# A change to a kernel

A Trainium2 kernel in raw Bass. Each change is traced through the code before it is run; then its result is given, and at the end why.

## The inputs

From the reference program:

~~~python
D_MODEL = 1024
BATCH = 1
SEQ = 512
DEPTH = 2
N_EVEN = (DEPTH + 1) // 2
N_ODD = DEPTH // 2
EPS = 1e-6
NEG_INF = -1e30
A_GROUPS = 4
A_GROUP_DIM = 128
A_CHUNK = 128
A_WIDTH = A_GROUPS * A_GROUP_DIM
B_HEADS = 8
B_KV_HEADS = 2
B_HEAD_DIM = 64
B_WIDTH = B_HEADS * B_HEAD_DIM
B_KV_WIDTH = B_KV_HEADS * B_HEAD_DIM
CMP_BLOCK = 32
CMP_STRIDE = 16
CMP_HIDDEN = 128
SLC_BLOCK = 64
SLC_TOPK = 16
WINDOW = 512
Q_BLOCK = 128
N_BRANCH = 3
MIX_WIDTH = A_WIDTH + B_WIDTH
EVEN_IN = 2 * A_WIDTH + B_WIDTH + 6 * B_KV_WIDTH + N_BRANCH * B_HEADS
EVEN_SPLITS = [int(c) for c in np.cumsum([A_WIDTH, A_WIDTH, B_WIDTH] + [B_KV_WIDTH] * 6)]
C_HEADS = 8
C_HEAD_DIM = 128
C_WIDTH = C_HEADS * C_HEAD_DIM
C_CHUNK = 64
ODD_IN = 4 * C_WIDTH
P_HEADS = 8
P_QDIM = 256
P_NKEYS = 128
P_TOPK = 16
P_EXPERTS = P_NKEYS * P_NKEYS
P_TOK_BLOCK = 128
kernel_name = "hybrid_gmlp_nsa_hgrn2_peer"
_drawn_inputs = setup_inputs
def setup_inputs(seed: int = 0) -> dict:
    key = jax.random.key(seed)
    ks = jax.random.split(key, 24)
    nrm = lambda k, shape, sc: jax.random.normal(k, shape, jnp.float32) * sc
    gain = lambda k, shape: 1.0 + 0.02 * jax.random.normal(k, shape, jnp.float32)
    return {
        "x": nrm(ks[0], (BATCH, SEQ, D_MODEL), 1.0),
        "norm_mix": gain(ks[1], (DEPTH, D_MODEL)),
        "norm_ffn": gain(ks[2], (DEPTH, D_MODEL)),
        "final_norm": gain(ks[3], (D_MODEL,)),
        "even_w_in": nrm(ks[4], (N_EVEN, D_MODEL, EVEN_IN), D_MODEL ** -0.5),
        "gmlp_ln_w": gain(ks[5], (N_EVEN, A_WIDTH)),
        "gmlp_w_s": nrm(ks[6], (N_EVEN, A_GROUPS, A_CHUNK, A_CHUNK), A_CHUNK ** -0.5),
        "gmlp_b_s": gain(ks[7], (N_EVEN, A_GROUPS, A_CHUNK)),
        "nsa_cmp_pos": nrm(ks[8], (N_EVEN, CMP_BLOCK, B_HEAD_DIM), 0.1),
        "nsa_ck_w1": nrm(ks[9], (N_EVEN, CMP_BLOCK * B_HEAD_DIM, CMP_HIDDEN), (CMP_BLOCK * B_HEAD_DIM) ** -0.5),
        "nsa_ck_w2": nrm(ks[10], (N_EVEN, CMP_HIDDEN, B_HEAD_DIM), CMP_HIDDEN ** -0.5),
        "nsa_cv_w1": nrm(ks[11], (N_EVEN, CMP_BLOCK * B_HEAD_DIM, CMP_HIDDEN), (CMP_BLOCK * B_HEAD_DIM) ** -0.5),
        "nsa_cv_w2": nrm(ks[12], (N_EVEN, CMP_HIDDEN, B_HEAD_DIM), CMP_HIDDEN ** -0.5),
        "even_w_out": nrm(ks[13], (N_EVEN, MIX_WIDTH, D_MODEL), MIX_WIDTH ** -0.5),
        "odd_w_in": nrm(ks[14], (N_ODD, D_MODEL, ODD_IN), D_MODEL ** -0.5),
        "hgrn_lower_bounds": nrm(ks[15], (DEPTH, C_WIDTH), 0.1),
        "hgrn_norm_w": gain(ks[16], (N_ODD, C_WIDTH)),
        "odd_w_out": nrm(ks[17], (N_ODD, C_WIDTH, D_MODEL), C_WIDTH ** -0.5),
        "peer_w_q": nrm(ks[18], (DEPTH, D_MODEL, P_HEADS * P_QDIM), D_MODEL ** -0.5),
        "peer_keys": nrm(ks[19], (DEPTH, P_HEADS, 2, P_NKEYS, P_QDIM // 2), (P_QDIM // 2) ** -0.5),
        "peer_u": nrm(ks[20], (DEPTH, P_EXPERTS, D_MODEL), D_MODEL ** -0.5),
        "peer_v": nrm(ks[21], (DEPTH, P_EXPERTS, D_MODEL), P_HEADS ** -0.5),
    }
def setup_inputs(seed=0):
    import zlib
    import numpy as np
    out = dict(_drawn_inputs(seed))
    spreads = {}
    factors = {'final_norm': 3.001, 'gmlp_ln_w': 2.728, 'hgrn_lower_bounds': 4.699, 'hgrn_norm_w': 3.397}
    for name, (base, spread) in spreads.items():
        noise = np.random.default_rng([zlib.crc32(name.encode()), seed]).standard_normal(out[name].shape)
        drawn = base * np.exp(spread * noise) if base else spread * noise
        out[name] = __import__('jax').numpy.asarray(drawn.astype(out[name].dtype))
    for name, factor in factors.items():
        out[name] = (out[name] * factor).astype(out[name].dtype)
    return out
~~~

## The kernel

This version passes the check below. Parts that the changes do not touch are left out, as marked.

~~~python
import concourse.bass as bass
from concourse import mybir
from contextlib import ExitStack
D_MODEL = 1024
SEQ = 512
DEPTH = 2
P = 128
TB = SEQ // P
KC = D_MODEL // P
EPS = 1e-6
NEG = -1e30
A_GROUPS = 4
B_HEADS = 8
HD = 64
CMP_BLOCK = 32
CMP_STRIDE = 16
N_CMP = (SEQ - CMP_BLOCK) // CMP_STRIDE + 1
W_EVEN = 2328
TM_UV = 1024
TM_ALL = 1304
C_HEADS = 8
LEVELS = 7
P_HEADS = 8
TOPK = 16
NKEYS = 128
ROW = 2 * D_MODEL
NBUF = 8
EARLY = 2
class Event:
    def __init__(self, sem, prime=2):
        self.sem, self.prime = sem, prime
    def at(self, n):
        return n + self.prime + 1
class Chain:
    def __init__(self, eng, sem):
        self.eng, self.sem, self.n = eng, sem, 0
    def __call__(self, ins):
        self.n += 1
        ins.then_inc(self.sem, 1)
        self.eng.wait_ge(self.sem, self.n)
    def reset(self):
        self.eng.sem_clear(self.sem)
        self.n = 0
def build(nc, x, wcol_mix, w_ffn, w_fin, w_even, ln_w, ws_t, b_s, pos, ck1, ck2, cv1, cv2, w_out_e,
          w_odd, lbs, hg_w, w_out_o, w_q, keys, uv, out):
    fp32 = mybir.dt.float32
    u32 = mybir.dt.uint32
    i32 = mybir.dt.int32
    ALU = mybir.AluOpType
    ACT = mybir.ActivationFunctionType
    AXX = mybir.AxisListType.X
    ds = bass.ds
    with ExitStack() as ctx:
        def sb(name, shape, dt=fp32):
            return ctx.enter_context(nc.sbuf_tensor(name, shape, dt))
        def sem(name):
            return ctx.enter_context(nc.semaphore(name))
        events = []
        def event(name, prime=2):
            e = Event(sem(name), prime)
            events.append(e)
            return e
        RA = sb("region_a", [P, KC * W_EVEN])
        RG = sb("region_g", [P, NBUF * ROW])
        RH = sb("region_h", [P, KC * SEQ])
        RC = sb("region_c", [P, 5632])
        X = sb("x_res", [P, TB + 1, D_MODEL])
        ident_z = sb("ident_z", [P, 2 * P])
        ident = ident_z[:, 0:P]
        alibi = sb("alibi", [P, SEQ])
        level_mask = sb("level_mask", [P, LEVELS + 1, P], i32)
        iota16 = sb("iota16", [P, TOPK])
        scan_keep = alibi
        half = sb("half", [P, 8])
        final_rstd = sb("final_rstd", [P, TB])
# ... lines 76 to 78 left out
        PS = ctx.enter_context(nc.psum_tensor("ps", [P, 8, 512], fp32))
        def carve(region, at, *shape):
            n = 1
            for s in shape:
                n *= s
            v = region[:, at:at + n]
            if len(shape) == 2:
                v = v.rearrange("p (a b) -> p a b", a=shape[0])
            if len(shape) == 3:
                v = v.rearrange("p (a b c) -> p a b c", a=shape[0], b=shape[1])
            return v
        def taker(region, start=0):
            at = [start]
            def take(*shape):
                n = 1
                for s in shape:
                    n *= s
                v = carve(region, at[0], *shape)
                at[0] += n
                assert at[0] <= region.shape[1], (at[0], region.shape)
                return v
            return take
        hT = carve(RH, 0, KC, SEQ)
        We = carve(RA, 0, KC, W_EVEN)
        tg = taker(RG)
        w_out_sb = tg(KC, D_MODEL)
        mixT = tg(KC, SEQ)
        qT = tg(4, SEQ)
# ... lines 107 to 145 left out
        slab = carve(RG, 0, 2, KC * 512)
        wo_odd = carve(RG, 0, KC, D_MODEL)
        og = taker(RG, 8192 + KC * SEQ)
        qs, kk, bb, fg, gs, iS, sigm, ob = (og(SEQ) for _ in range(8))
# ... lines 150 to 162 left out
        lbraw = sb("lbraw", [P, 2, 8])
        wq = carve(RA, 0, KC, 2 * D_MODEL)
        keysT = carve(RA, KC * 2 * D_MODEL, 2 * P_HEADS, NKEYS)
        gath = carve(RG, 0, NBUF, ROW)
        th = taker(RH)
        XN = th(D_MODEL)
        XN2 = th(D_MODEL)
        hTb = th(KC, P)
        wrow = th(D_MODEL)
        tp = taker(RC)
        diag = tp(NBUF, P)
        q_sb = tp(2, P)
        qT_sb = tp(2, P)
        s1 = tp(2, P)
        s2 = tp(2, P)
        cand = tp(2 * P)
        cand2 = tp(2 * P)
        oneh = tp(2, TOPK, TOPK)
        vtop = tp(2, TOPK)
        itop = tp(2, TOPK).bitcast(u32)
        itopf = tp(2, TOPK)
        best = tp(TOPK)
        bpos = tp(TOPK).bitcast(u32)
        bij = tp(2, TOPK).bitcast(u32)
        bijf = tp(2, TOPK)
        esel = tp(2, TOPK)
        experts = sb("experts", [P, 2 * TOPK], u32)
        gexp = tp(TOPK)
        gate = sb("gate", [P, 2, TOPK])
        gstat = sb("gstat", [P, 4])
        dots = tp(2 * TOPK)
        gact = tp(2 * TOPK)
        wts = tp(2 * TOPK)
        rsb = sb("rsb", [P, 1])
        wfin = level_mask[:].rearrange("p a b -> p (a b)").bitcast(fp32)
        primed = sem("primed")
        consts = sem("consts")
        pool_chain, dve_chain, act_chain = sem("pool_chain"), sem("dve_chain"), sem("act_chain")
        half_set = sem("half_set")
        x_in = [sem(f"x_in{tb}") for tb in range(TB)]
        fm_in, tm_in, wcol_in = sem("fm_in"), sem("tm_in"), sem("wcol_in")
        small_in, w1_in, wout_in = sem("small_in"), sem("w1_in"), sem("wout_in")
        dup_in = sem("dup_in")
        wq_in, ffn_in, lb_in = sem("wq_in"), sem("ffn_in"), sem("lb_in")
        slab_in = [sem("slab_in0"), sem("slab_in1")]
        fin_in, stored = sem("fin_in"), sem("stored")
        xss_ready, xrs_ready = event("xss_ready"), event("xrs_ready")
        ss_ready, rs_ready = event("ss_ready"), event("rs_ready")
        xn_ready, xT_done, hT_ready = event("xn_ready"), event("xT_done"), event("hT_ready")
        fm_done, fm_out = event("fm_done"), event("fm_out")
        tv_done, v_out = event("tv_done"), event("v_out")
        tm_done, uv_out, vsw_out = event("tm_done"), event("uv_out"), event("vsw_out")
        ln_ss, ln_rs, ln_done = event("ln_ss"), event("ln_rs"), event("ln_done")
        mix_done, a_ready, aT_done, aT_out = event("mix_done"), event("a_ready"), event("aT_done"), event("aT_out")
        posb_done, posb_out, hid_done, hid_out, cmp_done, cmp_out = (
            event(n) for n in ("posb_done", "posb_out", "hid_done", "hid_out", "cmp_done", "cmp_out"))
        q_staged, gate_sig = event("q_staged"), event("gate_sig")
        sc_done, z_ready, ec_ready, pc_ready, p_ready, pT_done, pT_out, pv_done, o_ready = (
            event(n) for n in ("sc_done", "z_ready", "ec_ready", "pc_ready", "p_ready", "pT_done", "pT_out",
                               "pv_done", "o_ready"))
        oT_done, oT_out = event("oT_done"), event("oT_out")
        cs_done, pcT_done, pcT_out = event("cs_done"), event("pcT_done"), event("pcT_out")
        wo_done, wo_out = event("wo_done"), event("wo_out")
        pr_done = event("pr_done")
        sig_ready, fg_ready, lf_ready, dd_ready, e_ready, qe_ready, ke_ready, lv_out = (
            event(n) for n in ("sig_ready", "fg_ready", "lf_ready", "dd_ready", "e_ready", "qe_ready",
                               "ke_ready", "lv_out"))
        lv_done = event("lv_done", 4)
        og_final = event("og_final")
        i_out, kds_ready, ebe_ready, kd_ready, kdT_done, kdT_out, kv_done, s_ready, oi_done, osq_ready = (
            event(n) for n in ("i_out", "kds_ready", "ebe_ready", "kd_ready", "kdT_done", "kdT_out", "kv_done",
                               "s_ready", "oi_done", "osq_ready"))
        oss_ready, ors_ready, og_ready, ogT_done, ogT_out = (
            event(n) for n in ("oss_ready", "ors_ready", "og_ready", "ogT_done", "ogT_out"))
        qk_ready, ig_free = event("qk_ready"), event("ig_free")
        pxn_ready, pxT_done, pxT_out = event("pxn_ready"), event("pxT_done"), event("pxT_out")
        rq_done, rq_out, rqT_done, rqT_out, rs_done, rs_out = (
            event(n) for n in ("rq_done", "rq_out", "rqT_done", "rqT_out", "rs_done", "rs_out"))
        routed, gexp_in, gexp_out = event("routed"), event("gexp_in"), event("gexp_out")
        dots_ready, diag_ready = event("dots_ready"), event("diag_ready")
        slot_done = event("slot_done", NBUF)
        acc_done, acc_out = event("acc_done"), event("acc_out")
        gathered = [sem(f"gathered{i}") for i in range(NBUF)]
        block = ctx.enter_context(nc.Block())
        def after(eng, ev, n):
            v = ev.at(n)
            if isinstance(v, int):
                eng.wait_ge(ev.sem, v)
            else:
                r = eng.to_reg(v)
                eng.wait_ge(primed, 1)
                eng.wait_ge(ev.sem, r)
        def reached(eng, s, v):
            if isinstance(v, int):
                eng.wait_ge(s, v)
            else:
                r = eng.to_reg(v)
                eng.wait_ge(primed, 1)
                eng.wait_ge(s, r)
        def bc(ap, n):
            shape = list(ap.shape)
            return ap.unsqueeze(len(shape)).broadcast_to(shape + [n])
        def bmid(ap, n):
            return ap.unsqueeze(1).broadcast_to([ap.shape[0], n, ap.shape[1]])
        def v3(ap, a):
            return ap.rearrange("p (a b) -> p a b", a=a)
        UNITS = 8
        def unit(i):
            return i // 2, i % 2
        OUT_BANKS = (0, 6, 0, 2)
        LAYER_SLOTS = TB * P_HEADS * TOPK
        LAYER_UNITS = TB * P_HEADS
# ... lines 275 to 327 left out
        def _(pool):
# ... lines 329 to 336 left out
            def inverse_root(src, dst, n, count):
                link(g.tensor_scalar(dst, src, 1.0 / count, EPS, ALU.mult, ALU.add))
                link(g.tensor_tensor(dst, dst, half[:, 0:n], ALU.pow))
# ... lines 340 to 378 left out
            def peer(layer):
# ... lines 380 to 383 left out
                def gathers(up):
                    for e in range(2):
                        after(pool, routed, up * 2 + (e + layer * (LAYER_UNITS + 1)))
                        for k in range(TOPK):
                            after(pool, slot_done, up * (2 * TOPK) + (e * TOPK + k - NBUF + layer * LAYER_SLOTS))
                            g.indirect_dma_start(
                                out=gath[:, k % NBUF, :], out_offset=None, in_=tab,
                                in_offset=bass.IndirectOffsetOnAxis(
                                    ap=experts[:, e * TOPK + k:e * TOPK + k + 1], axis=0),
                            ).then_inc(gathered[k % NBUF], 16)
                pool.wait_ge(wo_done.sem, wo_done.at(layer * TB + TB - 1))
                gathers(0)
# ... lines 396 to 425 left out
        def _(act):
# ... lines 427 to 430 left out
            for ch in range(8):
                act.wait_ge(fm_done.sem, fm_done.at(ch))
                dst = qT[:, ch, :] if ch < 4 else (kvc[:, ch - 4, :] if ch < 6 else kT[:, ch - 6, :])
                a.activation(dst, PS[:, 6 + ch % 2, :], ACT.Copy).then_inc(fm_out.sem, 1)
            def gmlp_out(tb):
                act.wait_ge(aT_done.sem, aT_done.at(tb))
                a.activation(mixT[:, 0:4, tb * P:(tb + 1) * P], v3(PS[:, 7, :], 4), ACT.Copy).then_inc(aT_out.sem, 1)
            for tb in range(TB):
                act.wait_ge(tv_done.sem, tv_done.at(tb))
# ... lines 440 to 446 left out
                a.activation(vsw[:, tb, :, :], PS[:, 3 * (tb % 2) + 2, 0:256].rearrange("p (a b) -> p a b", a=2),
                             ACT.Copy)
                a.activation(gates[:, tb, :], PS[:, 3 * (tb % 2) + 2, 256:280], ACT.Copy).then_inc(vsw_out.sem, 1)
                if tb == 0:
                    act.wait_ge(posb_done.sem, posb_done.at(0))
                    link(a.activation(posb[:], PS[:, 6, 0:2], ACT.Copy))
                    act.wait_ge(hid_done.sem, hid_done.at(0))
                    for kv in range(2):
# ... lines 455 to 457 left out
                    act.wait_ge(cmp_done.sem, cmp_done.at(0))
                    a.activation(kcmp[:], PS[:, 3, 0:N_CMP], ACT.Copy)
                    a.activation(vcmp[:], PS[0:N_CMP, 4, 0:2 * HD], ACT.Copy).then_inc(cmp_out.sem, 1)
            act.wait_ge(vsw_out.sem, vsw_out.at(TB - 1))
            link(a.activation(gates.rearrange("p a b -> p (a b)"), gates.rearrange("p a b -> p (a b)"), ACT.Sigmoid))
            act.sem_inc(gate_sig.sem, 1)
            gmlp_out(TB - 1)
            with act.Fori(0, 4) as c:
                after(act, sc_done, c * UNITS - 1)
                i = a.activation(qst, qT[:, ds(c, 1), :].rearrange("p a b -> p (a b)"), ACT.Copy)
                i.then_inc(q_staged.sem, 1)
                after(act, z_ready, c * (UNITS + 1))
                a.activation(pc.rearrange("p a b c -> p (a b c)"), pc.rearrange("p a b c -> p (a b c)"), ACT.Exp,
                             scale=0.125).then_inc(ec_ready.sem, 1)
                def exps(i):
                    qb, e = unit(i)
                    par, nk = i % 2, (qb + 1) * P
                    after(act, z_ready, c * (UNITS + 1) + (i + 1))
                    after(act, pT_done, c * UNITS + (i - 2))
                    for br in range(2):
                        last = a.activation(ps_[:, par, br * SEQ:br * SEQ + nk], zs[:, par, br * SEQ:br * SEQ + nk],
                                            ACT.Exp, bias=nmax[:, par, br:br + 1], scale=0.125,
                                            accum_out=sums[:, par, br:br + 1])
                    last.then_inc(p_ready.sem, 1)
                exps(0)
                after(act, pcT_done, c)
                a.activation(pcT[:, :, :, :].rearrange("p a b c -> p a (b c)"),
                             PS[0:N_CMP, 6:8, :], ACT.Copy).then_inc(pcT_out.sem, 1)
                for i in range(UNITS):
                    qb, e = unit(i)
                    par, nk = i % 2, (qb + 1) * P
                    after(act, pT_done, c * UNITS + i)
                    after(act, pv_done, c * UNITS + (i - 2))
                    a.activation(pTs[:, par, :].rearrange("p (a b) -> p a b", a=2)[:, :, 0:nk], PS[:, 4:6, 0:nk],
                                 ACT.Copy).then_inc(pT_out.sem, 1)
                    if i + 1 < UNITS:
                        exps(i + 1)
                after(act, oT_done, c)
                a.activation(mixT[:, ds(c + 4, 1), :].rearrange("p a b -> p (a b)"), PS[:, 4, :],
                             ACT.Copy).then_inc(oT_out.sem, 1)
            def peer(layer):
                U0, S0, B0 = layer * LAYER_UNITS, layer * LAYER_SLOTS, layer * (TB + 1)
                Q0, R0 = layer * (LAYER_UNITS + 2), layer * (LAYER_UNITS + 1)
                def soft(r):
                    after(act, gexp_in, r)
                    a.activation(gexp, best, ACT.Exp, bias=gstat[:, 0:1],
                                 accum_out=gstat[:, 1:2]).then_inc(gexp_out.sem, 1)
                def weigh(e, k, slot):
                    q = e * TOPK + k
                    after(act, dots_ready, slot)
                    link(a.activation(gact[:, q:q + 1], dots[:, q:q + 1], ACT.Gelu_apprx_tanh))
                    link(a.activation(wts[:, q:q + 1], gact[:, q:q + 1], ACT.Copy, scale=gate[:, e, k:k + 1]))
                    after(act, slot_done, slot - NBUF)
                    a.activation(diag[:, k % NBUF, :], ident, ACT.Copy,
                                 scale=wts[:, q:q + 1]).then_inc(diag_ready.sem, 1)
                def queries_out(r):
                    after(act, rq_done, r)
                    a.activation(q_sb, v3(PS[:, 4, 0:256], 2), ACT.Copy).then_inc(rq_out.sem, 1)
                def transposed_queries_out(r):
                    after(act, rqT_done, r)
                    a.activation(qT_sb, v3(PS[:, 5, 0:256], 2), ACT.Copy).then_inc(rqT_out.sem, 1)
                link.reset()
                act.wait_ge(pxT_done.sem, pxT_done.at(B0))
                for j in range(2):
                    i = a.activation(hTb[:, 4 * j:4 * j + 4, :], v3(PS[:, 2 + j, :], 4), ACT.Copy)
                i.then_inc(pxT_out.sem, 1)
                queries_out(Q0)
                transposed_queries_out(Q0)
                soft(R0)
                queries_out(Q0 + 1)
                transposed_queries_out(Q0 + 1)
                def pair(b, u, last):
                    for e in range(2):
                        after(act, routed, u + (e + R0))
                        for k in range(TOPK):
                            weigh(e, k, u * TOPK + (e * TOPK + k + S0))
                            if last and e == 0 and k == 0:
                                after(act, pxT_done, b + (B0 + 1))
                                after(act, rq_done, u + (Q0 + 1))
                                for j in range(2):
                                    i = a.activation(hTb[:, 4 * j:4 * j + 4, :], v3(PS[:, 2 + j, :], 4), ACT.Copy)
                                i.then_inc(pxT_out.sem, 1)
                            if k == 3:
                                soft(u + (e + 1 + R0))
                            if k == 6:
                                queries_out(u + (e + 2 + Q0))
                            if k == 8:
                                transposed_queries_out(u + (e + 2 + Q0))
                        link.reset()
                with act.Fori(0, TB) as b:
                    with act.Fori(0, P_HEADS // 2 - 1) as hp:
                        pair(b, b * P_HEADS + hp * 2, False)
                    pair(b, b * P_HEADS + (P_HEADS - 2), True)
            peer(0)
# ... lines 552 to 554 left out
            def sigmoids(h):
                after(act, pr_done, h)
                a.activation(sigm, PS[:, 1, :], ACT.Sigmoid)
                a.activation(dE[:, 0, :], PS[:, 0, :], ACT.Sigmoid).then_inc(sig_ready.sem, 1)
                gi = PS[:, 2:4, :].rearrange("p a (b c) -> p (a b) c", b=2)
                a.activation(v3(iS, 4), gi[:, :, 0:P], ACT.Copy)
                a.activation(v3(dE[:, 1, :], 4), gi[:, :, P:2 * P], ACT.Sigmoid).then_inc(i_out.sem, 1)
            def head_pair(hp, final):
                for e in range(2):
# ... lines 564 to 572 left out
                    after(act, kdT_done, h)
                    a.activation(kdT, PS[:, 6, :], ACT.Copy).then_inc(kdT_out.sem, 1)
                    after(act, oi_done, h)
                    a.activation(v3(eb, 4), v3(PS[:, 6, :], 4), ACT.Square).then_inc(osq_ready.sem, 1)
                    if not (final and e == 1):
                        sigmoids(h + 1)
                    after(act, ogT_done, h)
                    a.activation(mixT[:, ds(h, 1), :].rearrange("p a b -> p (a b)"), PS[:, 7, :],
                                 ACT.Copy).then_inc(ogT_out.sem, 1)
            sigmoids(0)
            with act.Fori(0, C_HEADS // 2 - 1) as hp:
                head_pair(hp, False)
            head_pair(C_HEADS // 2 - 1, True)
            peer(1)
        @block.vector
        def _(dve):
# ... lines 589 to 616 left out
            for tb in range(TB):
# ... lines 618 to 626 left out
                dve.wait_ge(ln_rs.sem, ln_rs.at(tb))
                v.tensor_tensor(v3(gvn, 4), v3(gvn, 4), bc(rstd[:, 4:8], P), ALU.mult).then_inc(ln_done.sem, 1)
                dve.wait_ge(mix_done.sem, mix_done.at(tb))
                dve.wait_ge(uv_out.sem, uv_out.at(tb))
# ... lines 631 to 651 left out
                def biased(i):
                    qb, e = unit(i)
                    par, nk = i % 2, (qb + 1) * P
                    after(dve, sc_done, c * UNITS + i)
                    after(dve, p_ready, c * UNITS + (i - 2))
                    z = zs[:, par, :].rearrange("p (a b) -> p a b", a=2)[:, :, 0:nk]
                    link(v.scalar_tensor_tensor(z, bmid(alibi[:, SEQ - nk:SEQ], 2), slope[:, e:e + 1],
                                                PS[:, 2 * par:2 * par + 2, 0:nk], ALU.mult, ALU.add))
                    link(v.tensor_reduce(nmax[:, par, :], z, AXX, ALU.max))
                    link(v.tensor_scalar(nmax[:, par, :], nmax[:, par, :], -0.125, None, ALU.mult))
                    dve.sem_inc(z_ready.sem, 1)
# ... lines 663 to 693 left out
            def final_norm(b):
                v.scalar_tensor_tensor(X[:, b, :], X[:, b, :], final_rstd[:, b:b + 1], wfin, ALU.mult, ALU.mult
                                       ).then_inc(og_final.sem, 1)
            def residual(layer, tb, mark):
                dve.wait_ge(wo_done.sem, wo_done.at(layer * TB + tb))
                p = OUT_BANKS[tb]
                link(v.tensor_tensor(X[:, tb, :].rearrange("p (a b) -> p a b", a=2),
                                     X[:, tb, :].rearrange("p (a b) -> p a b", a=2), PS[:, p:p + 2, :], ALU.add))
                dve.sem_inc(wo_out.sem, 1)
                link(v.tensor_tensor_reduce(out=XN, in0=X[:, tb, :], in1=X[:, tb, :], scale=1.0,
                                            scalar=0.0, op0=ALU.mult, op1=ALU.add, accum_out=stat[:, tb:tb + 1]))
                if mark:
                    dve.sem_inc(ss_ready.sem, 1)
            def peer(layer):
                U0, S0, B0 = layer * LAYER_UNITS, layer * LAYER_SLOTS, layer * (TB + 1)
                Q0, R0 = layer * (LAYER_UNITS + 2), layer * (LAYER_UNITS + 1)
                residual(layer, 0, True)
                dve.wait_ge(ffn_in, 16 * (layer + 1))
                dve.wait_ge(rs_ready.sem, rs_ready.at(3 * layer))
                def prologue(b):
                    link(v.tensor_copy(rsb[:], rstd[:, ds(b, 1)]))
                    link(v.scalar_tensor_tensor(XN2, X[:, ds(b, 1), :].rearrange("p a d -> p (a d)"), rsb[:], wrow,
                                                ALU.mult, ALU.mult))
                    dve.sem_inc(pxn_ready.sem, 1)
                def first8(vals, idx, src):
                    link(v.max(vals[:, 0:8], src))
                    link(v.max_index(idx[:, 0:8], vals[:, 0:8], src))
                def without8(vals, src, spare):
                    link(v.match_replace(spare, vals[:, 0:8], src, -3e38))
                def next8(vals, idx, spare):
                    link(v.max(vals[:, 8:16], spare))
                    link(v.max_index(idx[:, 8:16], vals[:, 8:16], spare))
                def scores_in(r):
                    after(dve, rs_done, r)
                    link(v.tensor_copy(s1, v3(PS[:, 6, 0:256], 2)))
                    dve.sem_inc(rs_out.sem, 1)
                    first8(vtop[:, 0, :], itop[:, 0, :], s1[:, 0, :])
                def scores_1():
                    without8(vtop[:, 0, :], s1[:, 0, :], s2[:, 0, :])
                    next8(vtop[:, 0, :], itop[:, 0, :], s2[:, 0, :])
                def scores_2():
                    first8(vtop[:, 1, :], itop[:, 1, :], s1[:, 1, :])
                    without8(vtop[:, 1, :], s1[:, 1, :], s2[:, 1, :])
                def scores_3():
                    next8(vtop[:, 1, :], itop[:, 1, :], s2[:, 1, :])
                    link(v.tensor_copy(itopf, itop))
                def sums_of_pairs():
                    link(v.tensor_tensor(v3(cand, TOPK), bc(vtop[:, 0, :], TOPK), bmid(vtop[:, 1, :], TOPK), ALU.add))
                    link(v.max(best[:, 0:8], cand))
                def best_1():
                    link(v.max_index(bpos[:, 0:8], best[:, 0:8], cand))
                    without8(best, cand, cand2)
                def best_2():
                    next8(best, bpos, cand2)
                    link(v.tensor_scalar(gstat[:, 0:1], best[:, 0:1], -1.0, None, ALU.mult))
                    dve.sem_inc(gexp_in.sem, 1)
                def places():
                    link(v.tensor_scalar(bij[:, 0, :], bpos, 4, None, ALU.logical_shift_right))
                    link(v.tensor_scalar(bij[:, 1, :], bpos, 15, None, ALU.bitwise_and))
                    link(v.tensor_copy(bijf, bij))
                def looked_up(p):
                    oh = oneh[:, p, :, :]
                    link(v.tensor_tensor(oh, bc(bijf[:, p, :], TOPK), bmid(iota16[:], TOPK), ALU.is_equal))
                    link(v.tensor_tensor(oh, oh, bmid(itopf[:, p, :], TOPK), ALU.mult))
                    link(v.tensor_reduce(esel[:, p, :], oh, AXX, ALU.add))
                def gates_of(e, r, slots):
                    link(v.scalar_tensor_tensor(experts[:, e * TOPK:(e + 1) * TOPK], esel[:, 0, :], float(NKEYS),
                                                esel[:, 1, :], ALU.mult, ALU.add))
                    after(dve, gexp_out, r)
                    link(v.reciprocal(gstat[:, 2:3], gstat[:, 1:2]))
                    after(dve, diag_ready, slots)
                    link(v.tensor_scalar(gate[:, e, :], gexp, gstat[:, 2:3], None, ALU.mult))
                    dve.sem_inc(routed.sem, 1)
                link(v.tensor_copy(rsb[:], rstd[:, 0:1]))
                link(v.scalar_tensor_tensor(XN2, X[:, 0, :], rsb[:], wrow, ALU.mult, ALU.mult))
                dve.sem_inc(pxn_ready.sem, 1)
                residual(layer, 1, False)
                scores_in(Q0)
                scores_1()
                scores_2()
                scores_3()
                sums_of_pairs()
                best_1()
                best_2()
                places()
                looked_up(0)
                looked_up(1)
                gates_of(0, R0, S0 - 1)
                residual(layer, 2, False)
                residual(layer, 3, True)
                scores_in(Q0 + 1)
                scores_1()
                scores_2()
                scores_3()
                link.reset()
                def dot_product(u, e, k):
                    buf = k % NBUF
                    rounds = TOPK // NBUF
                    reached(dve, gathered[buf], u * (16 * rounds) + 16 * (rounds * (U0 + e) + k // NBUF + 1))
                    q = e * TOPK + k
                    v.tensor_tensor_reduce(out=gath[:, buf, 0:D_MODEL], in0=gath[:, buf, 0:D_MODEL], in1=XN,
                                           scale=1.0, scalar=0.0, op0=ALU.mult, op1=ALU.add,
                                           accum_out=dots[:, q:q + 1]).then_inc(dots_ready.sem, 1)
                def pair(b, u, first, last):
                    for e in range(2):
                        for k in range(TOPK):
                            if not (first and e == 0 and k < EARLY):
                                dot_product(u, e, k)
                            if last and e == 0 and k == 0:
                                dve.wait_ge(rs_ready.sem, rs_ready.at(1 + 3 * layer))
                                prologue(b + 1)
                            if k == 0:
                                sums_of_pairs()
                            if k == 1:
                                best_1()
                            if k == 2:
                                best_2()
                            if k == 3:
                                places()
                            if k == 4:
                                looked_up(0)
                            if k == 5:
                                looked_up(1)
                            if k == 6:
                                gates_of(1 - e, u + (e + 1 + R0), u * TOPK + (e * TOPK + S0 - 1))
                            if k == 12:
                                scores_in(u + (e + 2 + Q0))
                            if k == 13:
                                scores_1()
                            if k == 14:
                                scores_2()
                            if k == 15:
                                scores_3()
                        link.reset()
                def one_block(b, final):
                    pair(b, b * P_HEADS, True, False)
                    with dve.Fori(1, P_HEADS // 2 - 1) as hp:
                        pair(b, b * P_HEADS + hp * 2, False, False)
                    pair(b, b * P_HEADS + (P_HEADS - 2), False, True)
                    if not final:
                        link(v.tensor_copy(XN, XN2))
                        for k in range(EARLY):
                            dot_product(b * P_HEADS + P_HEADS, 0, k)
                    if final and layer == DEPTH - 1:
                        dve.wait_ge(fin_in, 16)
                        dve.wait_ge(rs_ready.sem, rs_ready.at(5))
                        for done in range(TB - 1):
                            final_norm(done)
                    after(dve, acc_done, b + layer * TB)
                    xb = X[:, ds(b, 1), :].rearrange("p a (c d) -> p (a c) d", c=2)
                    link(v.tensor_tensor(v3(XN2, 2), xb, PS[:, 0:2, :], ALU.add))
                    dve.sem_inc(acc_out.sem, 1)
                    link(v.tensor_copy(xb, v3(XN2, 2)))
                    link(v.tensor_tensor_reduce(out=XN2, in0=XN2, in1=XN2, scale=1.0, scalar=0.0, op0=ALU.mult,
                                                op1=ALU.add, accum_out=rsb[:]))
                    link(v.tensor_copy(stat[:, ds(b, 1)], rsb[:]))
                    link.reset()
                link(v.tensor_copy(XN, XN2))
                for k in range(EARLY):
                    dot_product(0, 0, k)
                link.reset()
                with dve.Fori(0, TB - 1) as b:
                    one_block(b, False)
                dve.sem_inc(ss_ready.sem, 1)
                one_block(TB - 1, True)
                dve.sem_inc(ss_ready.sem, 1)
            peer(0)
            dve.wait_ge(rs_ready.sem, rs_ready.at(2))
            normed_transposed(1)
            link(v.memset(scan_keep[:], 1.0))
            link(v.memset(v3(scan_keep[:], TB)[:, :, 0:1], 0.0))
            link(v.memset(attn, 0.0))
            link(v.memset(qE, 0.0))
            link(v.memset(kE, 0.0))
            dve.wait_ge(lf_ready.sem, lf_ready.at(0))
            dve.wait_ge(lb_in, 16)
            link(v.tensor_scalar(lb[:, 1, :], lb[:, 0, :], -1.0, 1.0, ALU.mult, ALU.add))
            link.reset()
            with dve.Fori(0, C_HEADS // 2) as hp:
                for e in range(2):
# ... lines 874 to 876 left out
                    after(dve, sig_ready, h)
                    link(v.tensor_scalar(fg, sigm, lbst[:, 1, 0:1], lbst[:, 0, 0:1], ALU.mult, ALU.add))
                    link(v.tensor_scalar(kk, fg, -1.0, 1.0, ALU.mult, ALU.add))
                    link(v.tensor_scalar(fg, fg, 2.0 ** -63, None, ALU.max))
                    dve.sem_inc(fg_ready.sem, 1)
                    link(v.tensor_tensor(qs, PS[:, 0, :], dE[:, 0, :], ALU.mult))
                    dve.sem_inc(qk_ready.sem, 1)
                    after(dve, lf_ready, h + 1)
                    link(v.tensor_tensor_scan(bb, scan_keep[:], bb, 0.0, ALU.mult, ALU.add))
                    halves = "p (b h l) -> p b h l"
                    def distance(lev):
                        n = 1 << lev
                        b_ = bb.rearrange(halves, h=2, l=n)
                        d_ = dE[:, lev % 2, :].rearrange(halves, h=2, l=n)
                        ref = b_[:, :, 0, n - 1:n].broadcast_to([P, SEQ // (2 * n), n])
                        if lev >= 2:
                            after(dve, ke_ready, h * LEVELS + (lev - 2))
                            after(dve, qe_ready, h * LEVELS + (lev - 2))
                        link(v.tensor_tensor(d_[:, :, 0, :], ref, b_[:, :, 0, :], ALU.subtract))
                        v.tensor_tensor(d_[:, :, 1, :], b_[:, :, 1, :], ref, ALU.subtract).then_inc(dd_ready.sem, 1)
                    def evacuate(lev):
                        after(dve, lv_done, h * (LEVELS + 1) + lev)
                        link(v.copy_predicated(v3(attn, 4), bmid(level_mask[:, lev, :], 4),
                                               v3(PS[:, 4 + lev % 2, :], 4)))
                        dve.sem_inc(lv_out.sem, 1)
                    distance(0)
                    gi = PS[:, 2:4, :].rearrange("p a (b c) -> p (a b) c", b=2)
                    after(dve, i_out, h)
                    link(v.tensor_tensor(v3(gs, 4), gi[:, :, P:2 * P], v3(dE[:, 1, :], 4), ALU.mult))
                    dve.sem_inc(ig_free.sem, 1)
                    link(v.tensor_tensor(v3(gs, 4), v3(gs, 4), bmid(hgw[:, ds(h * P, P)], 4), ALU.mult))
                    for lev in range(LEVELS):
                        n = 1 << lev
# ... lines 910 to 918 left out
                        if lev:
                            evacuate(lev - 1)
                    link(v.tensor_tensor(v3(kd, 4), bc(v3(bb, 4)[:, :, P - 1], P), v3(bb, 4), ALU.subtract))
                    dve.sem_inc(kds_ready.sem, 1)
                    evacuate(LEVELS - 1)
# ... lines 924 to 938 left out
                    after(dve, ors_ready, h)
                    v.tensor_tensor(v3(ob, 4), v3(ob, 4), bc(rstd[:, 4:8], P), ALU.mult).then_inc(og_ready.sem, 1)
                    after(dve, ogT_done, h)
                    link.reset()
# ... lines 943 to 946 left out
        def _(pe):
            t = nc.tensor
            pe.wait_ge(primed, 1)
            def transposes(layer):
                for tb in range(TB):
                    n = layer * TB + tb
                    pe.wait_ge(xn_ready.sem, xn_ready.at(n))
                    pe.wait_ge(hT_ready.sem, hT_ready.at(n - 1))
                    for c in range(KC):
                        i = t.transpose(PS[:, c // 4, (c % 4) * P:(c % 4 + 1) * P], xnS[:, tb % 2, c * P:(c + 1) * P],
                                        ident)
                    i.then_inc(xT_done.sem, 1)
# ... lines 959 to 970 left out
            def token_major(tb, j):
                if j == 1:
                    pe.wait_ge(uv_out.sem, uv_out.at(tb - 2))
                    pe.wait_ge(vsw_out.sem, vsw_out.at(tb - 2))
                c0, c1 = ((0, 512), (512, 1024), (1024, TM_ALL))[j]
                for c in range(KC):
                    i = t.matmul(PS[:, 3 * (tb % 2) + j, 0:c1 - c0], hT[:, c, tb * P:(tb + 1) * P], We[:, c, c0:c1],
                                 start=c == 0, stop=c == KC - 1)
                if j != 2:
                    i.then_inc((tm_done if j == 0 else tv_done).sem, 1)
# ... lines 981 to 985 left out
            J = CMP_BLOCK // 2
# ... lines 987 to 1025 left out
                def scores(i):
                    qb, e = unit(i)
                    par, nk = i % 2, (qb + 1) * P
                    after(pe, z_ready, c * (UNITS + 1) + (i - 1) if i >= 2 else c * (UNITS + 1) + (i - 2))
                    r = slice(e * HD, (e + 1) * HD)
                    for br in range(2):
                        k_ = t.matmul(PS[:, 2 * par + br, 0:nk], qst[r, qb * P:(qb + 1) * P], kT[r, br, 0:nk],
                                      start=True, stop=True)
                    k_.then_inc(sc_done.sem, 1)
# ... lines 1035 to 1076 left out
            def project_out(layer, w, tb, js):
                for j in js:
                    for c in range(KC):
                        i = t.matmul(PS[:, OUT_BANKS[tb] + j, :], mixT[:, c, tb * P:(tb + 1) * P],
                                     w[:, c, j * 512:(j + 1) * 512], start=c == 0, stop=c == KC - 1)
                if 1 in js:
                    i.then_inc(wo_done.sem, 1)
            def peer(layer):
                U0, S0, B0 = layer * LAYER_UNITS, layer * LAYER_SLOTS, layer * (TB + 1)
                Q0, R0 = layer * (LAYER_UNITS + 2), layer * (LAYER_UNITS + 1)
                def block_transposes(n):
                    after(pe, pxn_ready, n)
                    for c in range(KC):
                        i = t.transpose(PS[:, 2 + c // 4, (c % 4) * P:(c % 4 + 1) * P], XN2[:, c * P:(c + 1) * P],
                                        ident)
                    i.then_inc(pxT_done.sem, 1)
                def queries(hcol, c0, c1):
                    for c in range(c0, c1):
                        i = t.matmul(PS[:, 4, 0:256], hTb[:, c, :], wq[:, c, ds(hcol * 256, 256)],
                                     start=c == 0, stop=c == KC - 1)
                    if c1 == KC:
                        i.then_inc(rq_done.sem, 1)
                def transposed_queries(r):
                    after(pe, rq_out, r)
                    for p in range(2):
                        i = t.transpose(PS[:, 5, p * P:(p + 1) * P], q_sb[:, p, :], ident)
                    i.then_inc(rqT_done.sem, 1)
                def scores(r, hcol):
                    after(pe, rqT_out, r)
                    after(pe, rs_out, r - 1)
                    for p in range(2):
                        i = t.matmul(PS[:, 6, p * P:(p + 1) * P], qT_sb[:, p, :],
                                     keysT[:, ds(hcol * 2 + p, 1), :].rearrange("p a b -> p (a b)"),
                                     start=True, stop=True)
                    i.then_inc(rs_done.sem, 1)
                def route(r, hcol):
                    queries(hcol, 0, KC)
                    transposed_queries(r)
                    scores(r, hcol)
                def zero_products(start, stop):
                    for j in range(2):
                        i = t.matmul(PS[:, j, :], ident_z[0:1, P:2 * P], alibi[0:1, :], start=start, stop=stop)
                    return i
                def pair(b, u, hcol, first, last):
                    for e in range(2):
                        r = u + (e + 2 + Q0)
                        h = e if last else hcol + (e + 2)
                        for k in range(TOPK):
                            if first and e == 0 and k == 0:
                                after(pe, acc_out, b + (layer * TB - 1))
                                zero_products(True, False)
                            if last and e == 0 and k == 0:
                                block_transposes(b + (B0 + 1))
                            if 2 <= k < 6:
                                if last and e == 0 and k == 2:
                                    after(pe, pxT_out, b + (B0 + 1))
                                queries(h, (k - 2) * 2, (k - 1) * 2)
                            if k == 8:
                                transposed_queries(r)
                            if k == 10:
                                scores(r, h)
                            after(pe, diag_ready, u * TOPK + (e * TOPK + k + S0))
                            for j in range(2):
                                i = t.matmul(PS[:, j, :], diag[:, k % NBUF, :],
                                             gath[:, k % NBUF, D_MODEL + j * 512:D_MODEL + (j + 1) * 512],
                                             start=False, stop=False)
                            i.then_inc(slot_done.sem, 1)
                w = (w_out_sb, wo_odd)[layer]
                pe.wait_ge(wout_in, 16 * (layer + 1))
                if layer == 0:
                    pe.wait_ge(oT_out.sem, oT_out.at(3))
                else:
                    pe.wait_ge(ogT_out.sem, ogT_out.at(C_HEADS - 1))
                project_out(layer, w, 0, (0, 1))
                project_out(layer, w, 1, (0, 1))
                block_transposes(B0)
                pe.wait_ge(wo_out.sem, wo_out.at(layer * TB))
                project_out(layer, w, 2, (0,))
                pe.wait_ge(wq_in, 32 * (layer + 1))
                pe.wait_ge(pxT_out.sem, pxT_out.at(B0))
                pe.wait_ge(wo_out.sem, wo_out.at(layer * TB + 1))
# ... lines 1158 to 1162 left out
                with pe.Fori(0, TB) as b:
                    pair(b, b * P_HEADS, 0, True, False)
                    with pe.Fori(1, P_HEADS // 2 - 1) as hp:
                        pair(b, b * P_HEADS + hp * 2, hp * 2, False, False)
                    pair(b, b * P_HEADS + (P_HEADS - 2), P_HEADS - 2, False, True)
                    zero_products(False, True).then_inc(acc_done.sem, 1)
            peer(0)
            pe.wait_ge(acc_out.sem, acc_out.at(TB - 1))
            transposes(1)
            pe.wait_ge(hT_ready.sem, hT_ready.at(2 * TB - 1))
            def projections(W, part, parts):
# ... lines 1174 to 1177 left out
                for (j, tb, c), w_ in zip(todo, cost):
                    mine = done * parts // sum(cost) == part
                    done += w_
                    if not mine:
                        continue
                    if tb is None:
# ... lines 1184 to 1191 left out
            FIRST = 3
            SHARES = FIRST + LEVELS + 1 + 4
            def head_pair(hp, final):
                for e in range(2):
                    h = hp * 2 + e
                    W = slab[:, 1 - e, :].rearrange("p (c n) -> p c n", c=KC)
                    more = not (final and e == 1)
                    def share(n):
                        if more:
                            if n == SHARES // 2:
                                after(pe, ig_free, h)
                            projections(W, n, SHARES)
# ... lines 1204 to 1255 left out
def kernel(**inputs):
# ... lines 1257 to 1260 left out
    def arr(name):
        return np.asarray(inputs[name])
    def chunks(w):
        return w.reshape(-1, 128, w.shape[-1]).transpose(1, 0, 2)
# ... lines 1265 to 1272 left out
    def two_positions(w):
        return w.reshape(16, 2, 64, -1).transpose(1, 2, 0, 3).reshape(128, 16, -1)
# ... lines 1275 to 1302 left out
    for name, a in data.items():
        a = np.ascontiguousarray(a)
        arrays[f"in_{name}_dram"] = a
        args[name] = nc.dram_tensor(f"in_{name}_dram", a.shape, mb.dt.from_np(a.dtype), kind="ExternalInput").ap()
    args["out"] = nc.dram_tensor("out_0_dram", (512, 1024), mb.dt.float32, kind="ExternalOutput").ap()
# ... lines 1308 to 1312 left out
~~~

## The check

Each version is built for the chip and then run in the instruction-level simulator with its race detector on. The run must end, and the outputs must be finite and agree with the reference within bounds. A version can fail by a data race, a semaphore race, a deadlock, NaN or inf, wrong values, a read of memory that it has not written, or a refusal by the build. The simulator fills memory that was never written with NaN and refuses most reads of bytes that still belong to an earlier tile.

## Change 1, to the kernel above

~~~diff
--- before.py
+++ after.py
@@ -26,6 +26,9 @@
 ROW = 2 * D_MODEL
 NBUF = 8
 EARLY = 2
+BY_VECTOR = (5, 13)
+BY_TENSOR = tuple(k for k in range(TOPK) if k not in BY_VECTOR)
+NT, NV = len(BY_TENSOR), len(BY_VECTOR)
 class Event:
     def __init__(self, sem, prime=2):
         self.sem, self.prime = sem, prime
@@ -194,6 +197,7 @@
         gact = tp(2 * TOPK)
         wts = tp(2 * TOPK)
         rsb = sb("rsb", [P, 1])
+        own = tp(D_MODEL)
         wfin = level_mask[:].rearrange("p a b -> p (a b)").bitcast(fp32)
         primed = sem("primed")
         consts = sem("consts")
@@ -240,6 +244,7 @@
             event(n) for n in ("rq_done", "rq_out", "rqT_done", "rqT_out", "rs_done", "rs_out"))
         routed, gexp_in, gexp_out = event("routed"), event("gexp_in"), event("gexp_out")
         dots_ready, diag_ready = event("dots_ready"), event("diag_ready")
+        weight_ready, own_added = event("weight_ready"), event("own_added")
         slot_done = event("slot_done", NBUF)
         acc_done, acc_out = event("acc_done"), event("acc_out")
         gathered = [sem(f"gathered{i}") for i in range(NBUF)]
@@ -502,12 +507,16 @@
                     after(act, gexp_in, r)
                     a.activation(gexp, best, ACT.Exp, bias=gstat[:, 0:1],
                                  accum_out=gstat[:, 1:2]).then_inc(gexp_out.sem, 1)
-                def weigh(e, k, slot):
+                def weigh(u, e, k):
                     q = e * TOPK + k
-                    after(act, dots_ready, slot)
+                    after(act, dots_ready, u * TOPK + (q + S0))
                     link(a.activation(gact[:, q:q + 1], dots[:, q:q + 1], ACT.Gelu_apprx_tanh))
-                    link(a.activation(wts[:, q:q + 1], gact[:, q:q + 1], ACT.Copy, scale=gate[:, e, k:k + 1]))
-                    after(act, slot_done, slot - NBUF)
+                    w = a.activation(wts[:, q:q + 1], gact[:, q:q + 1], ACT.Copy, scale=gate[:, e, k:k + 1])
+                    if k in BY_VECTOR:
+                        w.then_inc(weight_ready.sem, 1)
+                        return
+                    link(w)
+                    after(act, slot_done, u * TOPK + (q + S0 - NBUF))
                     a.activation(diag[:, k % NBUF, :], ident, ACT.Copy,
                                  scale=wts[:, q:q + 1]).then_inc(diag_ready.sem, 1)
                 def queries_out(r):
@@ -530,7 +539,7 @@
                     for e in range(2):
                         after(act, routed, u + (e + R0))
                         for k in range(TOPK):
-                            weigh(e, k, u * TOPK + (e * TOPK + k + S0))
+                            weigh(u, e, k)
                             if last and e == 0 and k == 0:
                                 after(act, pxT_done, b + (B0 + 1))
                                 after(act, rq_done, u + (Q0 + 1))
@@ -778,7 +787,7 @@
                 places()
                 looked_up(0)
                 looked_up(1)
-                gates_of(0, R0, S0 - 1)
+                gates_of(0, R0, U0 * NT - 1)
                 residual(layer, 2, False)
                 residual(layer, 3, True)
                 scores_in(Q0 + 1)
@@ -794,6 +803,12 @@
                     v.tensor_tensor_reduce(out=gath[:, buf, 0:D_MODEL], in0=gath[:, buf, 0:D_MODEL], in1=XN,
                                            scale=1.0, scalar=0.0, op0=ALU.mult, op1=ALU.add,
                                            accum_out=dots[:, q:q + 1]).then_inc(dots_ready.sem, 1)
+                def weighted(u, e, k):
+                    q, nth = e * TOPK + k, BY_VECTOR.index(k)
+                    after(dve, weight_ready, u * NV + (e * NV + nth + NV * U0))
+                    row = gath[:, k % NBUF, D_MODEL:ROW]
+                    link(v.scalar_tensor_tensor(own, row, wts[:, q:q + 1], own, ALU.mult, ALU.add))
+                    dve.sem_inc(own_added.sem, 1)
                 def pair(b, u, first, last):
                     for e in range(2):
                         for k in range(TOPK):
@@ -815,7 +830,7 @@
                             if k == 5:
                                 looked_up(1)
                             if k == 6:
-                                gates_of(1 - e, u + (e + 1 + R0), u * TOPK + (e * TOPK + S0 - 1))
+                                gates_of(1 - e, u + (e + 1 + R0), u * NT + (e * NT + U0 * NT - 1))
                             if k == 12:
                                 scores_in(u + (e + 2 + Q0))
                             if k == 13:
@@ -824,8 +839,11 @@
                                 scores_2()
                             if k == 15:
                                 scores_3()
+                            if k - 1 in BY_VECTOR:
+                                weighted(u, e, k - 1)
                         link.reset()
                 def one_block(b, final):
+                    link(v.memset(own, 0.0))
                     pair(b, b * P_HEADS, True, False)
                     with dve.Fori(1, P_HEADS // 2 - 1) as hp:
                         pair(b, b * P_HEADS + hp * 2, False, False)
@@ -841,8 +859,9 @@
                             final_norm(done)
                     after(dve, acc_done, b + layer * TB)
                     xb = X[:, ds(b, 1), :].rearrange("p a (c d) -> p (a c) d", c=2)
-                    link(v.tensor_tensor(v3(XN2, 2), xb, PS[:, 0:2, :], ALU.add))
+                    link(v.tensor_tensor(v3(XN2, 2), v3(own, 2), PS[:, 0:2, :], ALU.add))
                     dve.sem_inc(acc_out.sem, 1)
+                    link(v.tensor_tensor(XN2, XN2, xb.rearrange("p a b -> p (a b)"), ALU.add))
                     link(v.tensor_copy(xb, v3(XN2, 2)))
                     link(v.tensor_tensor_reduce(out=XN2, in0=XN2, in1=XN2, scale=1.0, scalar=0.0, op0=ALU.mult,
                                                 op1=ALU.add, accum_out=rsb[:]))
@@ -1135,7 +1154,12 @@
                                 transposed_queries(r)
                             if k == 10:
                                 scores(r, h)
-                            after(pe, diag_ready, u * TOPK + (e * TOPK + k + S0))
+                            if k in BY_VECTOR:
+                                after(pe, own_added, u * NV + (e * NV + BY_VECTOR.index(k) + NV * U0))
+                                t.matmul(PS[:, 0, 0:1], ident_z[0:1, P:2 * P], alibi[0:1, 0:1], start=False,
+                                         stop=False).then_inc(slot_done.sem, 1)
+                                continue
+                            after(pe, diag_ready, u * NT + (e * NT + BY_TENSOR.index(k) + U0 * NT))
                             for j in range(2):
                                 i = t.matmul(PS[:, j, :], diag[:, k % NBUF, :],
                                              gath[:, k % NBUF, D_MODEL + j * 512:D_MODEL + (j + 1) * 512],
~~~

### Trace

1. Hunks in order.
 - Constants: `BY_VECTOR = (5, 13)`, so NT = 14 and NV = 2.
 - `own = tp(D_MODEL)`: 1024 new columns of RC.
 - Two events with prime 2: `weight_ready`, `own_added`.
 - ACT `weigh`: slots 5 and 13 end at `wts` with a `weight_ready` increment, and no diag is written.
 - DVE: the `diag_ready` thresholds of `gates_of` count 14 per unit; new `weighted`; memset of `own` per block; the block sum becomes own + PSUM, then + X.
 - PE: slots 5 and 13 wait on `own_added` and issue a one-column matmul into bank 0 that increments `slot_done`; the other slots wait on `diag_ready` counted by 14.

2. Does `own` fit? RC columns: diag 1024; q_sb, qT_sb, s1, s2, cand, cand2 at 256 each make 2560; oneh 512 gives 3072; vtop, itop, itopf give 3168; best, bpos 3200; bij, bijf, esel 3296; gexp 3312; dots, gact, wts 3408; own 4432. The taker's assertion allows 5632, and the region itself is not enlarged.

3. Does another phase use RC columns 3408 to 4431 at the same time? The even and odd carvings are partly left out, as are the Pool program and ACT's lines 552 to 554, so overlap cannot be settled. The first memset of `own` comes after `residual(layer, 3, True)`, which waits for the projection of the last token block, so the mixer's data path has ended. The later reads of `own` are linked DVE operations. No printed line puts a live buffer there.

4. Are event counts right? `at(n)` is n + 3. In layer 0, u = 0, e = 0, the first vector weight has n = 0, the second n = 1, and e = 1 gives 2 and 3. A middle unit pair u = 10 begins at 20. Layer 1 starts at NV*U0 = 64, and layer 0 made 32 units × 2 = 64 increments. The last is 31*2 + 1 = 63. `own_added` uses the same formula, with one increment per `weighted`. Both events go through `event()`, so they join `events`; the priming lines are left out.

5. `diag_ready`: 14 per unit. PE at u = 0, e = 0, k = 6 uses BY_TENSOR.index(6) = 5: slots 0 to 4 gave n = 0 to 4, so 5 is correct. k = 15 gives 13. Layer 1 begins at U0*NT = 448 = 32*14. The initial `gates_of(0, R0, U0 * NT - 1)` asks for everything before this layer. The agreement is exact.

6. Can `gate` be overwritten while ACT still reads it for slot 13? `gates_of(1 - e, ...)` at k = 6 waits for the preceding unit's tensor slot 15. Slot 13's read carries `weight_ready`, and DVE has already waited for that in `weighted(u, e, 13)` at k = 14 of that unit. Both readers are ordered before the write.

7. `slot_done` still needs one increment for each of 16 slots. On tensor slots the pair of matmuls makes it; on slots 5 and 13 the one-column matmul makes it. The `continue` skips only the diag matmuls, since queries and transposes stand above it. ACT's `u * TOPK + (q + S0 - NBUF)` and Pool's gather count therefore remain true.

8. Is gather buffer 5 reused too soon? Slot 13's gather waits for slot 5. PE waits for `own_added` before making that increment, and DVE makes `own_added` after `link(v.scalar_tensor_tensor(own, row, ...))` has completed. For slot 21 the same holds through slot 13. The row's arrival is covered by `dot_product`, which waits on `gathered[5]` earlier on the same DVE stream. Writes of the dot product touch 0:D_MODEL; `row` is D_MODEL:ROW, so they are disjoint.

9. RAW and WAR on `wts`: ACT's write increments `weight_ready` and DVE waits. The next write to the same column needs a later `dots_ready`, issued after the linked `weighted`. `gact` is linked before the copy reads it. The unlinked copy writes a column no ACT diag activation reads.

10. Is there a cycle? At DVE k = 6, dot(6) needs gather 6 and so the previous unit's slot 14; `gates_of` needs ACT's `soft` from k = 3; `weighted(5)` needs ACT's k = 5, whose predecessors are slots 0 to 4. None requires slot 5. PE has finished its queries at k = 5 before it waits for `own_added`. At k = 8 PE needs ACT's `queries_out` after weigh 6, whose dot has already been issued. DVE k = 12 needs PE scores at k = 10, past slot 5, which `weighted(5)` released at k = 6. At k = 14, dot(14) needs slot 6 and `weighted(13)` needs ACT's weigh 12, hence slot 4. Next unit's dot(5) needs slot 13, released at the preceding k = 14. No cycle appears.

11. Early products cover only k = 0 and 1, so `first` never skips a vector slot's dot product. At block end all eight units have run `weighted(13)`, so `own` is complete before the sum.

12. Chain counts: the memset is link 1 after a `link.reset()` both before the loop and at the body's end. The first pair is outside the inner loop and resets at each e, so the inner loop starts from zero. On ACT the reset follows k = 15, a linked tensor slot.

13. The one-column matmul: weights `ident_z[0:1, P:2 * P]` are what `zero_products` uses, against one element of `alibi`, so it adds zero if those stay finite, as the bank's opening `zero_products` also needs. Flags are `start=False`, after `zero_products(True, False)` opened banks 0 and 1 in full. The PSUM page of the Trainium skill says a matmul without the first flag adds where bits are set, so the sum is kept. Bank 0 has no other reader until `acc_done`.

14. The sum: `v.tensor_tensor(v3(XN2, 2), v3(own, 2), PS[:, 0:2, :], ALU.add)` has one PSUM input, as the Trainium skill's PSUM page requires of VectorE, and shape [128, 2, 512]. `acc_out` may fire afterwards because X is then added from SBUF. `xb` is [P, 2, 512] with contiguous rows, so flattening gives 1024 matching XN2. Each step is linked. The next block's memset follows the linked read of `own`. Values are finite fp32 with a changed order of addition.

15. Weighing: the riskiest new access is DVE's read of the gathered row while Pool refills buffer 5; `dve.sem_inc(own_added.sem, 1)` feeding PE's `slot_done` closes it. The remaining doubt is the unseen occupancy of RC above column 3408. The forecast is a pass.

Verdict before the run: it passes the check (chance of passing: 85 in 100).

### Result

The version passed the check. It also gave the right result on a Trainium2 chip.

## Why change 1 passed

A near version failed with a semaphore race:

~~~text
SemaphoreRace: PE (I-8748) increments semaphore 213:slot_done from 13 to 14 and is not ordered after Pool (I-396)'s wait for it >= 9, which can be met by PE (I-8705) (incremented it to 9) and also by this update: on hardware the wait may pass after either.
~~~

From that version to this one (the hunks that bear on the fault; 6 others are left out):

~~~diff
--- before.py
+++ after.py
@@ -1154,10 +1155,10 @@
                             if k == 10:
                                 scores(r, h)
-                            after(pe, diag_ready, u * TOPK + (e * TOPK + k + S0))
                             if k in BY_VECTOR:
-                                nth = u * len(BY_VECTOR) + (e * len(BY_VECTOR) + BY_VECTOR.index(k) + len(BY_VECTOR) * U0)
-                                after(pe, own_added, nth)
-                                pe.sem_inc(slot_done.sem, 1)
+                                after(pe, own_added, u * NV + (e * NV + BY_VECTOR.index(k) + NV * U0))
+                                t.matmul(PS[:, 0, 0:1], ident_z[0:1, P:2 * P], alibi[0:1, 0:1], start=False,
+                                         stop=False).then_inc(slot_done.sem, 1)
                                 continue
+                            after(pe, diag_ready, u * NT + (e * NT + BY_TENSOR.index(k) + U0 * NT))
                             for j in range(2):
                                 i = t.matmul(PS[:, j, :], diag[:, k % NBUF, :],
~~~

The place most easily broken is the release of gather slots that the tensor engine no longer multiplies. Pool refills a buffer on a threshold of `slot_done`, so an increment that the threshold does not count must be ordered after those it counts, or after Pool's wait.

The near version released such a slot with `pe.sem_inc(slot_done.sem, 1)`, after waiting only for `diag_ready` and `own_added`. With prime 8, Pool's first real wait, for slot 0, is `>= 9`. Slots 0 to 4 bring the count to 13, so the rise from 13 to 14 is likely slot 5's `sem_inc` (I-8748), and I-8705 likely slot 0's last matmul. Slot 5's own waits show that ACT and DVE are done with their parts, but say nothing of matmul 0. If the increment landed early, Pool could overwrite buffer 0 while that matmul still reads it.

The Trainium skill's PSUM page gives the rule: semaphore operations run on the sequencer, which waits only for dispatch of earlier instructions, while matmuls complete in program order and their attached increments fire on completion. The message agrees.

The passing line is the one-column `t.matmul(PS[:, 0, 0:1], ...)` with `.then_inc(slot_done.sem, 1)`: its increment queues behind all earlier matmuls. Its zero weights, `ident_z[0:1, P:2 * P]`, and `start=False` leave the sum alone.

The trace in hindsight. The forecast was right. Steps 7 and 8 came nearest to deciding it: they found one increment per slot, and `own_added` before the increment for buffer 5. Neither asked whether slot 5's increment could pass those of slots 0 to 4, which is what the near version's race turned on; step 13 treated the one-column matmul only as harmless arithmetic. So the main risk, to buffer 0, went unclosed, and step 15 named buffer 5 instead. Step 3 rested on left-out carvings of RC, and step 4 left the priming unseen; the simulator pass and the correct chip result speak against a fault in either for these runs.

To carry over. When a PE slot loses its matmuls but must still release a buffer through a counted semaphore, check that the replacement increment is attached to a tensor-engine instruction that completes behind the earlier ones, not to a sequencer `sem_inc` that is ordered neither after the increments a wait counts nor after that wait.
